# Gated convolution layer, dilated attention layer and final RMS norm

A Trainium2 kernel in Tile, and a series of changes to it. Each change is traced through the code, then its result is given.

Activations lie feature-major, and large products are done as three `F32R` matmuls over a high and a low half made by `split`, `load_w` and `modulate`. Layer 0 normalises `x`, applies `in_proj` with a three-tap convolution, and stores the residual to `x1_d`. Layer 1 writes gates, values and rotated queries and keys to DRAM tiles. Then `stream` walks 192 units of two query blocks, with `pass1` at step t, `flip` 38 steps later and `apply` one step after that, while the `exchange_*` steps merge the softmax statistics of the three rates and `finish` multiplies by the gate. Pools with counted slots hold the tiles, and the tile framework inserts the waits between tracked reads and writes; the last phase projects `y0` and the reloaded `y_d` chunks and applies the final norm.

## The inputs

The reference program's inputs, by name, type and shape:

~~~text
x: float32 [1, 2048, 1024]
c: float32 [1, 1024]
norm_g: float32 [2, 1024]
w_mod: float32 [2, 1024, 3072]
b_mod: float32 [2, 3072]
conv_w_in: float32 [1, 1024, 4096]
conv_k: float32 [1, 3, 1024]
conv_w_out: float32 [1, 1024, 1024]
dil_w_in: float32 [1, 1024, 8192]
dil_w_out: float32 [1, 1024, 1024]
swa_w_in: float32 [0, 1024, 2560]
swa_sink: float32 [0, 16]
swa_w_out: float32 [0, 1024, 1024]
diff_w_in: float32 [0, 1024, 4096]
diff_lambda: float32 [0, 4, 64]
diff_subln_g: float32 [0, 128]
diff_w_out: float32 [0, 1024, 1024]
final_g: float32 [1024]
~~~

## The kernel

This version passes the check below.

~~~python
import concourse.bass as bass
import concourse.tile as tile
from concourse import mybir
from concourse.masks import make_identity
F32 = mybir.dt.float32
F32R = mybir.dt.float32r
AF = mybir.ActivationFunctionType
ALU = mybir.AluOpType
AX = mybir.AxisListType
PSUM = bass.MemoryType.PSUM
DRAM = bass.MemoryType.DRAM
P = 128
S = 2048
D = 1024
KT = D // P
CH = 512
NCH = S // CH
NH = 8
NG = 3
RATES = (1, 4, 16)
EPS = 1e-6
SCALE = 128.0 ** -0.5
C_C, C_G, C_FG, C_B, C_K, C_END = 0, 8, 24, 32, 80, 104
def build(tc, nc, a):
    V, SC, G, PE, SY = nc.vector, nc.scalar, nc.gpsimd, nc.tensor, nc.sync
    const = tc.alloc_tile_pool(name="const", bufs=1)
    dram = tc.alloc_tile_pool(name="dram", bufs=1, space=DRAM)
    x1_d = [dram.tile([P, KT, CH], F32, name=f"x1_d{c}") for c in range(NCH)]
    q_d = [[dram.tile([P, S], F32, name=f"q_d{h}_{g}") for g in range(NG)] for h in range(NH)]
    k_d = [[dram.tile([P, S], F32, name=f"k_d{h}_{g}") for g in range(NG)] for h in range(NH)]
    z_d = [dram.tile([P, S], F32, name=f"z_d{h}") for h in range(NH)]
    v_d = [dram.tile([S, P], F32, name=f"v_d{h}") for h in range(NH)]
    y_d = [dram.tile([P, S], F32, name=f"y_d{h}") for h in range(NH)]
    st_d = [dram.tile([2, NG, S], F32, name=f"st_d{h}") for h in range(NH)]
    al_d = [dram.tile([NG, S], F32, name=f"al_d{h}") for h in range(NH)]
    sm = const.tile([P, C_END], F32, name="sm")
    SY.dma_start(out=sm, in_=a["small"])
    ident = const.tile([P, P], F32, name="ident")
    make_identity(nc, ident)
    ones = const.tile([P, P], F32, name="ones")
    V.memset(ones, 1.0)
    sc = const.tile([P, KT], F32, name="sc")
    SC.activation(out=sc, in_=sm[:, C_C:C_C + KT], func=AF.Silu)
    mod = const.tile([P, 48], F32, name="mod")
    amul = const.tile([P, 2 * KT], F32, name="amul")
    tl = const.tile([P, KT], F32, name="tl")
    ps_mm = tc.alloc_tile_pool(name="ps_mm", bufs=7, space=PSUM)
    ps_s = tc.alloc_tile_pool(name="ps_s", bufs=1, space=PSUM)
    def mod_cols(pool, layer, j0, bufs, kb):
        n = 4 * P
        acc = pool.tile([P, n], F32, name="macc", bufs=1)
        for k0 in range(0, KT, kb):
            w = pool.tile([P, kb, n], F32, name="mw", bufs=bufs)
            SY.dma_start(out=w, in_=a["w_mod"][layer, k0 * P:(k0 + kb) * P, j0 * P:j0 * P + n]
                         .rearrange("(k p) n -> p k n", p=P))
            for i in range(kb):
                kt = k0 + i
                if kt == 0:
                    V.tensor_scalar(out=acc, in0=w[:, i, :], scalar1=sc[:, 0:1], scalar2=None, op0=ALU.mult)
                else:
                    V.scalar_tensor_tensor(out=acc, in0=w[:, i, :], scalar=sc[:, kt:kt + 1], in1=acc,
                                           op0=ALU.mult, op1=ALU.add)
        col = layer * 24 + j0
        ps = ps_mm.tile([P, CH], F32, name="mm")
        for j in range(4):
            PE.transpose(out=ps[:, j * P:(j + 1) * P], in_=acc[:, j * P:(j + 1) * P], identity=ident)
        V.tensor_reduce(out=mod[:, col:col + 4], in_=ps.rearrange("p (j k) -> p j k", k=P),
                        op=ALU.add, axis=AX.X)
        V.tensor_tensor(out=mod[:, col:col + 4], in0=mod[:, col:col + 4],
                        in1=sm[:, C_B + col:C_B + col + 4], op=ALU.add)
        if 8 <= j0 < 16:
            o = layer * KT + j0 - 8
            V.scalar_tensor_tensor(out=amul[:, o:o + 4], in0=mod[:, col:col + 4], scalar=1.0,
                                   in1=sm[:, C_G + o:C_G + o + 4], op0=ALU.add, op1=ALU.mult)
    def load_w(w, raws, src, j0=0, ncol=None):
        ncol = ncol or src.shape[-1]
        n = 1024 // src.shape[-1]
        for k0 in range(0, KT, n):
            raw = raws.tile([P, n, src.shape[-1]], F32, name="wraw", bufs=2)
            sl = slice(k0, k0 + n)
            cl = slice(j0, j0 + src.shape[-1])
            SY.dma_start(out=raw, in_=src[:, sl, :])
            SC.copy(out=w[:, 0, sl, cl], in_=raw)
            G.tensor_tensor(out=w[:, 1, sl, cl], in0=raw, in1=w[:, 0, sl, cl].bitcast(F32), op=ALU.subtract)
    def load_pair(wpool, s0, s1=None):
        w = wpool.tile([P, 2, KT, 2 * P], F32R, name="w", bufs=2)
        load_w(w, wpool, s0)
        if s1 is not None:
            load_w(w, wpool, s1, P)
        return w
    def gemm(ps, lhs, rhs, kts=range(KT), start=True, stop=True):
        n = len(kts)
        for i, kt in enumerate(kts):
            for j, (l, r) in enumerate(((0, 0), (0, 1), (1, 0))):
                PE.matmul(ps, lhs(l, kt), rhs(r, kt), start=start and i == 0 and j == 0,
                          stop=stop and i == n - 1 and j == 2)
    def w_of(w, j=0):
        return lambda l, kt: w[:, l, kt, j * P:(j + 1) * P]
    def h_of(slot, lo=0, n=None):
        hi = lo + (n or slot.shape[-1])
        return lambda r, kt: slot[:, r, kt, lo:hi]
    def split(hi, lo, src):
        SC.copy(out=hi, in_=src)
        V.tensor_tensor(out=lo, in0=src, in1=hi.bitcast(F32), op=ALU.subtract)
    def rstd_pe(pool, xs, n):
        ps = ps_s.tile([P, CH], F32, name="ss")
        for kt, x in enumerate(xs):
            sq = pool.tile([P, CH], F32, name="sq", bufs=2)[:, 0:n]
            SC.activation(out=sq, in_=x, func=AF.Square)
            PE.matmul(ps[:, 0:n], ones, sq, start=kt == 0, stop=kt == KT - 1)
        return rstd_ps(pool, ps, n)
    def rstd_of(pool, acc, n):
        ps = ps_s.tile([P, CH], F32, name="ss")
        PE.matmul(ps[:, 0:n], ones, acc[:, 0:n], start=True, stop=True)
        return rstd_ps(pool, ps, n)
    def rstd_ps(pool, ps, n):
        var = pool.tile([P, CH], F32, name="var", bufs=1)[:, 0:n]
        r = pool.tile([P, CH], F32, name="rstd", bufs=1)[:, 0:n]
        V.tensor_scalar(out=var, in0=ps[:, 0:n], scalar1=1.0 / D, scalar2=EPS, op0=ALU.mult, op1=ALU.add)
        SC.activation(out=r, in_=var, func=AF.Sqrt)
        V.reciprocal(out=r, in_=r)
        V.scalar_tensor_tensor(out=var, in0=var, scalar=-0.5, in1=r, op0=ALU.mult, op1=ALU.mult)
        V.tensor_tensor(out=var, in0=var, in1=r, op=ALU.mult)
        V.scalar_tensor_tensor(out=r, in0=var, scalar=1.5, in1=r, op0=ALU.add, op1=ALU.mult)
        return r
    class SumSq:
        def __init__(self, pool, n):
            self.pool, self.n = pool, n
            self.acc = pool.tile([P, CH], F32, name="acc", bufs=2)[:, 0:n]
            self.first = True
        def add(self, x):
            if self.first:
                SC.activation(out=self.acc, in_=x, func=AF.Square)
                self.first = False
                return
            sq = self.pool.tile([P, CH], F32, name="sq", bufs=1)[:, 0:self.n]
            SC.activation(out=sq, in_=x, func=AF.Square)
            V.tensor_tensor(out=self.acc, in0=self.acc, in1=sq, op=ALU.add)
    def modulate(slot, xs, r, layer):
        for kt in range(KT):
            x = xs[kt]
            o = layer * KT + kt
            am = amul[:, o:o + 1]
            sh = mod[:, layer * 24 + kt:layer * 24 + kt + 1]
            hi, lo = slot[:, 0, kt, :], slot[:, 1, kt, :]
            if kt % 2 == 0:
                V.scalar_tensor_tensor(out=x, in0=x, scalar=am, in1=r, op0=ALU.mult, op1=ALU.mult)
                SC.activation(out=hi, in_=x, func=AF.Identity, bias=sh)
                V.scalar_tensor_tensor(out=lo, in0=x, scalar=sh, in1=hi.bitcast(F32), op0=ALU.add, op1=ALU.subtract)
            else:
                G.tensor_tensor(out=x, in0=x, in1=r, op=ALU.mult)
                V.tensor_scalar(out=x, in0=x, scalar1=am, scalar2=sh, op0=ALU.mult, op1=ALU.add)
                SC.copy(out=hi, in_=x)
                G.tensor_tensor(out=lo, in0=x, in1=hi.bitcast(F32), op=ALU.subtract)
    def load_xs(pool, src, o, n, w=None):
        xs = []
        for kt in range(KT):
            x = pool.tile([P, w or CH], F32, name="xk" if w is None else "xh", bufs=10 if w is None else KT)[:, 0:n]
            SY.dma_start(out=x, in_=src[:, kt, o:o + n])
            xs.append(x)
        return xs
    def norm(pool, slot, xs, layer):
        n = slot.shape[-1]
        s = SumSq(pool, n)
        for x in xs:
            s.add(x)
        modulate(slot, xs, rstd_of(pool, s.acc, n), layer)
    wp = tc.alloc_tile_pool(name="wp", bufs=2, side="right")
    hp = tc.alloc_tile_pool(name="hA", bufs=1, side="right")
    st = tc.alloc_tile_pool(name="st", bufs=1)
    NA = 342
    hA = []
    xs0 = load_xs(st, a["x"], 0, NA)
    r0 = rstd_pe(st, xs0, NA)
    wA = [load_pair(wp, a["w0"][0], a["w0"][1])]
    for j0 in (0, 8, 4, 12):
        mod_cols(st, 0, j0, 3, 2)
    for i in range(3):
        s = hp.tile([P, 2, KT, NA], F32R, name=f"hA{i}")
        if i == 0:
            modulate(s, xs0, r0, 0)
        else:
            xs0 = load_xs(st, a["x"], i * NA, NA)
            modulate(s, xs0, rstd_pe(st, xs0, NA), 0)
        hA.append(s)
    st.release()
    yp = tc.alloc_tile_pool(name="yp", bufs=2)
    bgs = iter([(0, 16), (0, 20), (1, 0), (1, 4), (1, 8), (1, 12), (1, 16), (1, 20)])
    def in_proj(half, hs, ys):
        lp = tc.alloc_tile_pool(name=f"l0{half}", bufs=2)
        T0 = 0 if half == 0 else S // 2
        n_in = [s.shape[-1] for s in hs]
        tot = sum(n_in)
        for e in range(KT):
            t = lp.tile([P, 1028], F32, name="t")
            if half == 0:
                V.memset(t[:, 0:1], 0.0)
                w = wA.pop() if wA else load_pair(wp, a["w0"][4 * e], a["w0"][4 * e + 1])
            else:
                V.tensor_copy(out=t[:, 0:1], in_=tl[:, e:e + 1])
                V.memset(t[:, tot + 1:tot + 2], 0.0)
                w = load_pair(wp, a["w0"][4 * e], a["w0"][4 * e + 1])
            o = 0
            for s, n in zip(hs, n_in):
                pc = ps_mm.tile([P, CH], F32, name="mm")[:, 0:n]
                gemm(pc, w_of(w, 0), h_of(s))
                px = ps_mm.tile([P, CH], F32, name="mm")[:, 0:n]
                gemm(px, w_of(w, 1), h_of(s))
                cg = lp.tile([P, CH], F32, name="cg")[:, 0:n]
                SC.copy(out=cg, in_=pc)
                V.tensor_tensor(out=t[:, 1 + o:1 + o + n], in0=px, in1=cg, op=ALU.mult)
                o += n
            if half == 0:
                V.tensor_copy(out=tl[:, e:e + 1], in_=t[:, S // 2:S // 2 + 1])
            w = load_pair(wp, a["w0"][4 * e + 2], a["w0"][4 * e + 3])
            o = 0
            for s, n in zip(hs, n_in):
                n = min(n, S // 2 - o)
                pz = ps_mm.tile([P, CH], F32, name="mm")[:, 0:n]
                gemm(pz, w_of(w, 0), h_of(s, 0, n))
                pb = ps_mm.tile([P, CH], F32, name="mm")[:, 0:n]
                gemm(pb, w_of(w, 1), h_of(s, 0, n))
                u = lp.tile([P, CH], F32, name="u")[:, 0:n]
                SC.activation(out=u, in_=pz, func=AF.Silu)
                V.tensor_tensor(out=u, in0=pb, in1=u, op=ALU.mult)
                cv = lp.tile([P, CH], F32, name="cv")[:, 0:n]
                kc = [sm[:, C_K + q * KT + e:C_K + q * KT + e + 1] for q in range(3)]
                SC.activation(out=cv, in_=t[:, o:o + n], func=AF.Copy, scale=kc[0])
                V.scalar_tensor_tensor(out=cv, in0=t[:, o + 1:o + 1 + n], scalar=kc[1], in1=cv,
                                       op0=ALU.mult, op1=ALU.add)
                V.scalar_tensor_tensor(out=cv, in0=t[:, o + 2:o + 2 + n], scalar=kc[2], in1=cv,
                                       op0=ALU.mult, op1=ALU.add)
                V.tensor_tensor(out=cv, in0=cv, in1=u, op=ALU.mult)
                for c in range(2):
                    lo, hi = max(o, c * CH), min(o + n, (c + 1) * CH)
                    if lo < hi:
                        sl = slice(lo - c * CH, hi - c * CH)
                        split(ys[c][:, 0, e, sl], ys[c][:, 1, e, sl], cv[:, lo - o:hi - o])
                o += n
            if e % 2:
                mod_cols(lp, *next(bgs), 2, 1)
        lp.release()
    def y_tile():
        return yp.tile([P, 2, KT, CH], F32R, name="y")
    ys = [y_tile(), y_tile()]
    in_proj(0, hA, ys)
    hp.release()
    hp = tc.alloc_tile_pool(name="hB", bufs=2, side="right")
    op = tc.alloc_tile_pool(name="oA", bufs=1)
    hB = []
    for pd in range(KT // 2):
        w = load_pair(wp, a["wo0"][2 * pd], a["wo0"][2 * pd + 1])
        for c in range(2):
            for j in range(2):
                d = 2 * pd + j
                x = op.tile([P, CH], F32, name="xo", bufs=2)
                SY.dma_start(out=x, in_=a["x"][:, d, c * CH:(c + 1) * CH])
                ps = ps_mm.tile([P, CH], F32, name="mm")
                gemm(ps, w_of(w, j), h_of(ys[c]))
                V.scalar_tensor_tensor(out=x, in0=ps, scalar=mod[:, 16 + d:17 + d], in1=x,
                                       op0=ALU.mult, op1=ALU.add)
                SY.dma_start(out=x1_d[c][:, d, :], in_=x)
        if pd < 2:
            s = hp.tile([P, 2, KT, CH], F32R, name="hB")
            norm(op, s, load_xs(op, a["x"], (pd + 2) * CH, CH), 0)
            hB.append(s)
    op.release()
    ys = [y_tile(), y_tile()]
    in_proj(1, hB, ys)
    hp.release()
    hp = tc.alloc_tile_pool(name="hC", bufs=2, side="right")
    op = tc.alloc_tile_pool(name="oB", bufs=1)
    h1 = {}
    for c in (2, 3):
        xs = load_xs(op, a["x"], c * CH, CH)
        ss = SumSq(op, CH)
        for pd in range(KT // 2):
            w = load_pair(wp, a["wo0"][2 * pd], a["wo0"][2 * pd + 1])
            for j in range(2):
                d = 2 * pd + j
                ps = ps_mm.tile([P, CH], F32, name="mm")
                gemm(ps, w_of(w, j), h_of(ys[c - 2]))
                V.scalar_tensor_tensor(out=xs[d], in0=ps, scalar=mod[:, 16 + d:17 + d], in1=xs[d],
                                       op0=ALU.mult, op1=ALU.add)
                SY.dma_start(out=x1_d[c][:, d, :], in_=xs[d])
                ss.add(xs[d])
            if c == 2 and pd in (0, 2):
                cc = pd // 2
                h1[cc] = hp.tile([P, 2, KT, CH], F32R, name="hC")
                for lo in (0, CH // 2):
                    norm(op, h1[cc][:, :, :, lo:lo + CH // 2], load_xs(op, x1_d[cc], lo, CH // 2, CH // 2), 1)
        r = rstd_of(op, ss.acc, CH)
        h1[c] = y_tile()
        modulate(h1[c], xs, r, 1)
    def z_part(w, pr, cs):
        for c in cs:
            for j in range(2):
                ps = ps_mm.tile([P, CH], F32, name="mm")
                gemm(ps, w_of(w, j), h_of(h1[c]))
                zs = op.tile([P, CH], F32, name="xk", bufs=10)
                SC.activation(out=zs, in_=ps, func=AF.Silu)
                SY.dma_start(out=z_d[2 * pr + j][:, c * CH:(c + 1) * CH], in_=zs)
    wz = [load_pair(wp, a["wz"][0], a["wz"][1]), load_pair(wp, a["wz"][2], a["wz"][3])]
    z_part(wz[0], 0, (0, 1, 2))
    z_part(wz[1], 1, (0, 1, 2))
    z_part(wz[0], 0, (3,))
    z_part(wz[1], 1, (3,))
    for pr in (2, 3):
        z_part(load_pair(wp, a["wz"][2 * pr], a["wz"][2 * pr + 1]), pr, range(NCH))
    op.release()
    l1 = tc.alloc_tile_pool(name="l1", bufs=1)
    cos = l1.tile([P, S], F32, name="cos")
    sin = l1.tile([P, S], F32, name="sin")
    SY.dma_start(out=cos, in_=a["cos"])
    SY.dma_start(out=sin, in_=a["sin"])
    l1v = tc.alloc_tile_pool(name="l1v", bufs=1)
    for p in range(NCH):
        w = load_pair(wp, a["wv"][p])
        for c in range(NCH):
            vt = l1v.tile([P, 4, 2 * P], F32, name="vt", bufs=2)
            for tb in range(0, 4, 2):
                ps = ps_mm.tile([P, CH], F32, name="mm")
                for j in range(2):
                    gemm(ps[:, j * 2 * P:(j + 1) * 2 * P], h_of(h1[c], (tb + j) * P, P),
                         lambda l, kt: w[:, l, kt, :])
                SC.copy(out=vt[:, tb:tb + 2, :].rearrange("p t n -> p (t n)"), in_=ps)
            for j in range(2):
                SY.dma_start(out=v_d[2 * p + j][c * CH:(c + 1) * CH, :].rearrange("(t q) e -> q t e", q=P),
                             in_=vt[:, :, j * P:(j + 1) * P])
    l1v.release()
    l1r = tc.alloc_tile_pool(name="l1r", bufs=2)
    for hd in range(NH):
        for g in range(NG):
            r = RATES[g]
            n = CH // r
            u = (hd * NG + g) * 2
            w = load_pair(wp, a["wqk"][u], a["wqk"][u + 1])
            Rs = [l1r.tile([P, S], F32, name=f"R{j}", bufs=1) for j in range(2)]
            for c in (3, 2, 0, 1):
                cs = slice(c * CH, (c + 1) * CH)
                for j in range(2):
                    ps = ps_mm.tile([P, CH], F32, name="mm")
                    gemm(ps, w_of(w, j), h_of(h1[c]))
                    sw = l1r.tile([P, CH], F32, name="sw", bufs=1)
                    SC.copy(out=sw[0:64], in_=ps[64:128])
                    SC.copy(out=sw[64:128], in_=ps[0:64])
                    m1 = l1r.tile([P, CH], F32, name="m1", bufs=1)
                    V.tensor_tensor(out=m1, in0=ps, in1=cos[:, cs], op=ALU.mult)
                    G.tensor_tensor(out=sw, in0=sw, in1=sin[:, cs], op=ALU.mult)
                    V.tensor_tensor(out=Rs[j].rearrange("p (r j) -> p j r", r=r)[:, c * n:(c + 1) * n, :],
                                    in0=m1.rearrange("p (j r) -> p j r", r=r),
                                    in1=sw.rearrange("p (j r) -> p j r", r=r), op=ALU.add)
            SY.dma_start(out=q_d[hd][g], in_=Rs[0])
            SY.dma_start(out=k_d[hd][g], in_=Rs[1])
    l1r.release()
    l1.release()
    yp.release()
    hp.release()
    wp.release()
    ps_s.release()
    ps_mm.release()
    LAG = 38
    UN = 24
    sl2 = tc.alloc_tile_pool(name="sl2", bufs=1)
    qkp = tc.alloc_tile_pool(name="qkp", bufs=2)
    at = tc.alloc_tile_pool(name="at", bufs=2, side="right")
    ps_t = tc.alloc_tile_pool(name="ps_t", bufs=3, space=PSUM)
    ps_o = tc.alloc_tile_pool(name="ps_o", bufs=2, space=PSUM)
    ps_q = tc.alloc_tile_pool(name="ps_q", bufs=3, space=PSUM, side="right")
    mask = at.tile([P, 7 * P], F32, name="mask", bufs=1)
    SY.dma_start(out=mask, in_=a["mask"])
    NB = (16, 4, 1)
    stats, qk, prs, als, vts, zts, Os, po_now, aqs, pts = {}, {}, {}, {}, {}, {}, {}, {}, {}, {}
    def block(g, b):
        res, i = divmod(b, NB[g])
        base = res * (S // RATES[g])
        if g == 2:
            return base, [(base, b)], 6 * P
        last = S // RATES[g] - P
        vi = i if g == 0 else 4 * i + res
        step = 1 if g == 0 else 4
        chunks = [(base + max(0, i * P - 64), vi), (base + min(last, i * P + 64), vi + step)]
        return base + i * P, chunks, (2 if i == 0 else 4 if i == NB[g] - 1 else 0) * P
    def load_qk(hd, g, u):
        if u == 0:
            qk[hd, g] = [qkp.tile([P, S], F32, name=n) for n in ("q", "k")]
            SY.dma_start(out=qk[hd, g][0], in_=q_d[hd][g])
            SY.dma_start(out=qk[hd, g][1], in_=k_d[hd][g])
    def pass1(hd, g, u):
        if u == 0 and g == 0:
            stats[hd] = at.tile([P, NG, 2, 16], F32, name="stat")
        q, k = qk[hd, g]
        stat = stats[hd]
        pq = ps_q.tile([P, 2, 2 * P], F32, name="pq")
        pr = at.tile([P, 2, 2 * P], F32, name="pr", bufs=LAG + 2)
        prs[hd, g, u] = pr
        for j in range(2):
            b = 2 * u + j
            q0, chunks, mcol = block(g, b)
            n = len(chunks) * P
            if n == P or chunks[1][0] - chunks[0][0] == P:
                PE.matmul(pq[:, j, 0:n], q[:, q0:q0 + P], k[:, chunks[0][0]:chunks[0][0] + n], start=True, stop=True)
            else:
                for ci, (kk, _) in enumerate(chunks):
                    PE.matmul(pq[:, j, ci * P:(ci + 1) * P], q[:, q0:q0 + P], k[:, kk:kk + P], start=True, stop=True)
            V.tensor_tensor_reduce(out=pr[:, j, 0:n], in0=pq[:, j, 0:n], in1=mask[:, mcol:mcol + n],
                                   scale=-SCALE, scalar=3.0e38, op0=ALU.add, op1=ALU.min,
                                   accum_out=stat[:, g, 0, b:b + 1])
            SC.activation(out=pr[:, j, 0:n], in_=pr[:, j, 0:n], func=AF.Exp, scale=-1.0,
                          bias=stat[:, g, 0, b:b + 1], accum_out=stat[:, g, 1, b:b + 1])
    def exchange_a(hd):
        stat = stats.pop(hd)
        pst = ps_t.tile([P, 2, 2, P], F32, name="pt").rearrange("p a b q -> p (a b q)")
        PE.transpose(out=pst[0:96, 0:P], in_=stat.rearrange("p g s b -> p (g s b)"), identity=ident)
        sT = at.tile([96, P], F32, name="sT", bufs=1)
        SC.copy(out=sT[0:32].rearrange("p (r a) -> p r a", r=16),
                in_=pst[0:32, 0:P].rearrange("p (a r) -> p r a", r=16))
        SC.copy(out=sT[32:64].rearrange("p (b a) -> p b a", b=4),
                in_=pst[32:64, 0:P].rearrange("p (a b) -> p b a", b=4))
        SC.copy(out=sT[64:96], in_=pst[64:96, 0:P])
        for s_ in range(2):
            SY.dma_start(out=st_d[hd][s_, 0].rearrange("(r i a) -> i r a", r=16, a=8),
                         in_=sT[16 * s_:16 * s_ + 16].rearrange("p (r a) -> p r a", r=16))
            for res in range(4):
                p0 = 32 + 16 * s_ + 4 * res
                SY.dma_start(out=st_d[hd][s_, 1].rearrange("(b r i a) -> r i b a", b=4, r=4, a=32)[res],
                             in_=sT[p0:p0 + 4].rearrange("p (b a) -> p b a", b=4))
            SY.dma_start(out=st_d[hd][s_, 2].rearrange("(r a) -> r a", a=P), in_=sT[64 + 16 * s_:64 + 16 * s_ + 16])
    def exchange_b(hd):
        al = at.tile([P, 2, NG, 16], F32, name="al", bufs=1)
        SY.dma_start(out=al, in_=st_d[hd].rearrange("s g (q t) -> q s g t", t=16))
        nm = at.tile([P, 16], F32, name="nm", bufs=1)
        V.tensor_tensor(out=nm, in0=al[:, 0, 0, :], in1=al[:, 0, 1, :], op=ALU.min)
        V.tensor_tensor(out=nm, in0=nm, in1=al[:, 0, 2, :], op=ALU.min)
        ex = at.tile([P, NG, 16], F32, name="ex", bufs=1)
        for g in range(NG):
            V.tensor_tensor(out=ex[:, g, :], in0=nm, in1=al[:, 0, g, :], op=ALU.subtract)
        SC.activation(out=ex, in_=ex, func=AF.Exp)
        V.tensor_tensor(out=al[:, 1], in0=al[:, 1], in1=ex, op=ALU.mult)
        V.tensor_tensor(out=nm, in0=al[:, 1, 0, :], in1=al[:, 1, 1, :], op=ALU.add)
        V.tensor_tensor(out=nm, in0=nm, in1=al[:, 1, 2, :], op=ALU.add)
        V.reciprocal(out=nm, in_=nm)
        for g in range(NG):
            V.tensor_tensor(out=ex[:, g, :], in0=ex[:, g, :], in1=nm, op=ALU.mult)
        SY.dma_start(out=al_d[hd].rearrange("g (q t) -> q g t", t=16), in_=ex)
    def exchange_c(hd):
        aT = at.tile([16, NG, P], F32, name="aT", bufs=1)
        SY.dma_start(out=aT[:, 0, :].rearrange("p (r a) -> p r a", r=16),
                     in_=al_d[hd][0].rearrange("(r i a) -> i r a", r=16, a=8))
        for res in range(4):
            SY.dma_start(out=aT[4 * res:4 * res + 4, 1, :].rearrange("p (b a) -> p b a", b=4),
                         in_=al_d[hd][1].rearrange("(b r i a) -> r i b a", b=4, r=4, a=32)[res])
        SY.dma_start(out=aT[:, 2, :], in_=al_d[hd][2].rearrange("(r a) -> r a", a=P))
        aQ = at.tile([16, 2, P], F32, name="aQ", bufs=1)
        V.tensor_copy(out=aQ[:, 0, :].rearrange("p (a r) -> p r a", r=16),
                      in_=aT[:, 0, :].rearrange("p (r a) -> p r a", r=16))
        V.tensor_copy(out=aQ[:, 1, :].rearrange("p (a b) -> p b a", b=4),
                      in_=aT[:, 1, :].rearrange("p (b a) -> p b a", b=4))
        aqs[hd] = (aQ, aT)
    def exchange_d(hd):
        aQ, aT = aqs.pop(hd)
        pa = ps_t.tile([P, 2, 2, P], F32, name="pt").rearrange("p a b q -> p (a b q)")
        for g in range(NG):
            PE.transpose(out=pa[:, 16 * g:16 * g + 16], in_=aQ[:, g, :] if g < 2 else aT[:, 2, :],
                         identity=ident[0:16, 0:16])
        als[hd] = at.tile([P, NG * 16], F32, name="alq")
        V.tensor_copy(out=als[hd], in_=pa[:, 0:48])
    def load_v(hd, g, u):
        if u:
            return
        vt = at.tile([P, 20, P], F32, name="v")
        vd = v_d[hd]
        if g == 0:
            SY.dma_start(out=vt[:, 0, :], in_=vd[0:P, :])
            SY.dma_start(out=vt[:, 1:16, :], in_=vd[64:S - 64, :].rearrange("(j q) e -> q j e", q=P))
            SY.dma_start(out=vt[:, 16, :], in_=vd[S - P:S, :])
        elif g == 1:
            va = vt.rearrange("p (j c) e -> p j (c e)", c=4)
            SY.dma_start(out=va[:, 0, :], in_=vd[0:4 * P, :].rearrange("(q c) e -> q (c e)", c=4))
            SY.dma_start(out=va[:, 1:4, :], in_=vd[256:S - 256, :].rearrange("(j q c) e -> q j (c e)", q=P, c=4))
            SY.dma_start(out=va[:, 4, :], in_=vd[S - 4 * P:S, :].rearrange("(q c) e -> q (c e)", c=4))
        else:
            SY.dma_start(out=vt[:, 0:16, :], in_=vd.rearrange("(q c) e -> q c e", c=16))
        vts[hd, g] = vt
    def scale(hd, g, u):
        pr, al = prs[hd, g, u], als[hd]
        n = P if g == 2 else 2 * P
        for j in range(2):
            b = 2 * u + j
            eng = G if j == 0 and u % 2 == 0 else V
            eng.tensor_scalar(out=pr[:, j, 0:n], in0=pr[:, j, 0:n], scalar1=al[:, 16 * g + b:16 * g + b + 1],
                              scalar2=None, op0=ALU.mult)
    def flip(hd, g, u):
        pr = prs.pop((hd, g, u))
        pt = ps_t.tile([P, 2, 2, P], F32, name="pt")
        nc_ = 1 if g == 2 else 2
        for j in range(2):
            for ci in range(nc_):
                PE.transpose(out=pt[:, j, ci, :], in_=pr[:, j, ci * P:(ci + 1) * P], identity=ident)
        ptS = at.tile([P, 2, 2, P], F32, name="ptS", bufs=3)
        if u % 3 == 0:
            V.tensor_copy(out=ptS[:, :, 0:nc_, :], in_=pt[:, :, 0:nc_, :])
        else:
            SC.copy(out=ptS[:, :, 0:nc_, :], in_=pt[:, :, 0:nc_, :])
        pts[hd, g, u] = ptS
    def apply(hd, g, u):
        if u == 0 and g == 0:
            Os[hd] = at.tile([P, S], F32, name="O")
        if u == 0 and g == 2:
            zts[hd] = at.tile([P, S], F32, name="zt", bufs=1)
            SY.dma_start(out=zts[hd], in_=z_d[hd])
        vt, ptS = vts[hd, g], pts.pop((hd, g, u))
        if u % 2 == 0:
            po_now[0] = ps_o.tile([P, 4, P], F32, name="po")
        po = po_now[0]
        for j in range(2):
            b = 2 * u + j
            _, chunks, _ = block(g, b)
            for ci, (_, vc) in enumerate(chunks):
                PE.matmul(po[:, b % 4, :], vt[:, vc, :], ptS[:, j, ci, :], start=ci == 0, stop=ci == len(chunks) - 1)
        if u % 2 == 0:
            return
        b4 = 2 * (u - 1)
        O = Os[hd]
        src = po.rearrange("p b q -> p (b q)")
        if g == 0:
            SC.copy(out=O[:, b4 * P:(b4 + 4) * P], in_=src)
        else:
            n = 4 // NB[g]
            dst = O.rearrange("p (j r) -> p r j", r=RATES[g])[:, b4 // NB[g]:b4 // NB[g] + n, :]
            V.tensor_tensor(out=dst, in0=src.rearrange("p (r j) -> p r j", r=n), in1=dst, op=ALU.add)
    def finish(hd):
        O, zt = Os.pop(hd), zts.pop(hd)
        for c in range(NCH) if hd == NH - 1 else ():
            cs = slice(c * CH, (c + 1) * CH)
            V.tensor_tensor(out=O[:, cs], in0=O[:, cs], in1=zt[:, cs], op=ALU.mult)
            if c == 0:
                split(y0[:, 0, hd, :], y0[:, 1, hd, :], O[:, cs])
        if hd < NH - 1:
            G.tensor_tensor(out=O, in0=O, in1=zt, op=ALU.mult)
            split(y0[:, 0, hd, :], y0[:, 1, hd, :], O[:, 0:CH])
        G.dma_start(out=y_d[hd], in_=O)
    order = [(hd, g, u) for hd in range(NH) for g in range(NG) for u in range(8)]
    def stream(t):
        for what, lag in ((load_qk, -4), (pass1, 0), (load_v, LAG - 8), (scale, LAG - 3), (flip, LAG), (apply, LAG + 1)):
            if 0 <= t - lag < len(order):
                what(*order[t - lag])
        for what, lag in ((exchange_a, 0), (exchange_b, 4), (exchange_c, 8), (exchange_d, 11), (finish, LAG + 3)):
            k = t - (UN - 1) - lag
            if k >= 0 and k % UN == 0 and k // UN < NH:
                what(k // UN)
    y0 = sl2.tile([P, 2, KT, CH], F32R, name="y0")
    for t in range(-4, len(order)):
        stream(t)
    qkp.release()
    ps_q.release()
    wp = tc.alloc_tile_pool(name="wp2", bufs=3)
    ps_m = tc.alloc_tile_pool(name="ps_m", bufs=3, space=PSUM, side="right")
    def wo1(pool, d, bufs):
        w = pool.tile([P, 2, KT, P], F32R, name="wo", bufs=bufs)
        load_w(w, wp, a["wo1"][d])
        return w
    def load_y(slot, pool, c, kts=range(KT)):
        for kt in kts:
            yt = pool.tile([P, CH], F32, name="yt", bufs=1)
            SY.dma_start(out=yt, in_=y_d[kt][:, c * CH:(c + 1) * CH])
            split(slot[:, 0, kt, :], slot[:, 1, kt, :], yt)
    wos = [wo1(wp, d, 3) for d in range(3)]
    early = []
    for t in range(len(order), len(order) + LAG + 4):
        stream(t)
        d, m = divmod(t - len(order), 4)
        if m == 3 and d < 3:
            ps = ps_m.tile([P, CH], F32, name="mo")
            gemm(ps, w_of(wos[d]), h_of(y0), range(KT - 2), stop=False)
            early.append(ps)
    for kt in (KT - 2, KT - 1):
        for d in range(3):
            gemm(early[d], w_of(wos[d]), h_of(y0), [kt], start=False, stop=kt == KT - 1)
    at.release()
    ps_o.release()
    ps_t.release()
    ps_m2 = tc.alloc_tile_pool(name="ps_m2", bufs=4, space=PSUM)
    ps_s = tc.alloc_tile_pool(name="ps_s2", bufs=1, space=PSUM)
    wp3 = tc.alloc_tile_pool(name="wp3", bufs=5, side="right")
    o1 = tc.alloc_tile_pool(name="o1", bufs=2, side="right")
    for d in range(3, KT):
        wos.append(wo1(wp3, d, 5))
    def out_chunk(c, lo, n, y, pre=()):
        xs = load_xs(o1, x1_d[c], lo, n)
        ss = SumSq(o1, n)
        for d in range(KT):
            if d < len(pre):
                ps = pre[d]
            else:
                ps = ps_m2.tile([P, CH], F32, name="mo2")[:, 0:n]
                gemm(ps, w_of(wos[d]), h_of(y, lo, n))
            V.scalar_tensor_tensor(out=xs[d], in0=ps, scalar=mod[:, 40 + d:41 + d], in1=xs[d],
                                   op0=ALU.mult, op1=ALU.add)
            ss.add(xs[d])
        r = rstd_of(o1, ss.acc, n)
        for d in range(KT):
            V.scalar_tensor_tensor(out=xs[d], in0=xs[d], scalar=sm[:, C_FG + d:C_FG + d + 1],
                                   in1=r, op0=ALU.mult, op1=ALU.mult)
            SY.dma_start(out=a["out"][:, d, c * CH + lo:c * CH + lo + n], in_=xs[d])
    out_chunk(0, 0, CH, y0, early)
    for c in range(1, NCH):
        y = o1.tile([P, 2, KT, CH], F32R, name="y1", bufs=2)
        load_y(y, o1, c)
        for lo, n in ([(0, CH)] if c < NCH - 1 else [(0, CH // 2), (CH // 2, CH // 2)]):
            out_chunk(c, lo, n, y)
    for p_ in (o1, wp3, ps_s, ps_m2, ps_m, wp, sl2, dram, const):
        p_.release()
def kernel(x, c, norm_g, w_mod, b_mod, conv_w_in, conv_k, conv_w_out, dil_w_in, dil_w_out,
           swa_w_in, swa_sink, swa_w_out, diff_w_in, diff_lambda, diff_subln_g, diff_w_out, final_g):
    import numpy as np
    import concourse.bacc as bacc
    from concourse.bass_utils import run_bass_kernel_spmd
    con = np.ascontiguousarray
    x, c, norm_g, w_mod, b_mod = (np.asarray(t) for t in (x, c, norm_g, w_mod, b_mod))
    conv_w_in, conv_k, conv_w_out = (np.asarray(t) for t in (conv_w_in, conv_k, conv_w_out))
    dil_w_in, dil_w_out, final_g = (np.asarray(t) for t in (dil_w_in, dil_w_out, final_g))
    def tiles(w, n=P):
        return con(w.reshape(KT, P, -1, n).transpose(2, 1, 0, 3))
    arrays = {}
    arrays["x"] = con(x[0].reshape(S, KT, P).transpose(2, 1, 0))
    cols = np.concatenate([c.reshape(-1, P), norm_g.reshape(-1, P), final_g.reshape(-1, P),
                           b_mod.reshape(-1, P), conv_k.reshape(-1, P)], axis=0)
    arrays["small"] = con(cols.T)
    arrays["w_mod"] = con(w_mod)
    wi = tiles(conv_w_in[0]).reshape(4, KT, P, KT, P)
    arrays["w0"] = con(wi[[1, 2, 3, 0]].transpose(1, 0, 2, 3, 4)).reshape(4 * KT, P, KT, P)
    arrays["wo0"] = tiles(conv_w_out[0])
    wd = tiles(dil_w_in[0])
    wq = wd[0:24].reshape(NG, NH, P, KT, P)
    wk = wd[24:48].reshape(NG, NH, P, KT, P)
    arrays["wqk"] = con(np.stack([wq, wk], axis=2).transpose(1, 0, 2, 3, 4, 5)).reshape(48, P, KT, P)
    arrays["wv"] = tiles(con(dil_w_in[0][:, 6144:7168]), 2 * P)
    arrays["wz"] = con(wd[56:64])
    arrays["wo1"] = tiles(dil_w_out[0])
    inv = (10000.0 ** (-np.arange(0, P, 2, dtype=np.float64) / P)).astype(np.float32)
    ang = np.arange(S, dtype=np.float32)[:, None] * inv[None, :]
    cs, sn = np.cos(ang).T, np.sin(ang).T
    arrays["cos"] = con(np.concatenate([cs, cs], axis=0))
    arrays["sin"] = con(np.concatenate([-sn, sn], axis=0))
    qi = np.arange(P)[:, None]
    ki = np.arange(P)[None, :]
    band = lambda off: np.where(np.abs(ki + off - qi) <= 64, 0.0, -1e30).astype(np.float32)
    left, right, mid = band(-64), band(64), band(0)
    first = np.where(ki < 64, mid, np.float32(-1e30))
    last = np.where(ki >= 64, mid, np.float32(-1e30))
    arrays["mask"] = con(np.concatenate([left, right, first, right, left, last, mid], axis=1))
    nc = bacc.Bacc("TRN2", target_bir_lowering=False, num_devices=1)
    aps = {}
    for n, v in arrays.items():
        aps[n] = nc.dram_tensor(f"in_{n}", v.shape, F32, kind="ExternalInput").ap()
    aps["out"] = nc.dram_tensor("out", (P, KT, S), F32, kind="ExternalOutput").ap()
    with tile.TileContext(nc) as tc:
        build(tc, nc, aps)
    r = run_bass_kernel_spmd(nc, [{f"in_{n}": v for n, v in arrays.items()}], core_ids=[0])
    out = np.asarray(r.results[0]["out"]).reshape(P, KT, S)
    return con(out.transpose(2, 1, 0)).reshape(1, S, D)
~~~

## The check

Each version is built for the chip and then run in the instruction-level simulator with its race detector on. The run must end, and the outputs must be finite and agree with the reference within bounds. A version can fail by a data race (a PSUM bank conflict among them), a semaphore race, a deadlock, NaN or inf, wrong values, a read of memory that it has not written, or a refusal by the build. The simulator fills memory that was never written with NaN and refuses most reads of bytes that still belong to an earlier tile. Tile gives a tile its slot at its first write; tiles of one tag take their slots in the order in which the code first writes them, while other ready work may be reordered; a deadlock over slots is found when the kernel is built.

## Change 1, to the kernel above

~~~diff
--- before.py
+++ after.py
@@ -537,8 +537,9 @@
             if c == 0:
                 split(y0[:, 0, hd, :], y0[:, 1, hd, :], O[:, cs])
         if hd < NH - 1:
-            G.tensor_tensor(out=O, in0=O, in1=zt, op=ALU.mult)
+            V.tensor_tensor(out=O[:, 0:CH], in0=O[:, 0:CH], in1=zt[:, 0:CH], op=ALU.mult)
             split(y0[:, 0, hd, :], y0[:, 1, hd, :], O[:, 0:CH])
+            G.tensor_tensor(out=O[:, CH:], in0=O[:, CH:], in1=zt[:, CH:], op=ALU.mult)
         G.dma_start(out=y_d[hd], in_=O)
     order = [(hd, g, u) for hd in range(NH) for g in range(NG) for u in range(8)]
     def stream(t):
~~~

In `finish`, for every head but the last, the multiply of `O` by `zt` is divided: `V` does columns `0:CH` before `split`, and `G` does the remaining columns after it. Two things are to be checked: whether the two multiplies together cover each column of `O` exactly once before `G.dma_start` stores it to `y_d`, and whether `split` reads only columns of `O` already multiplied.

`O` is a `[P, S]` tile with 2048 columns, and `CH` is 512. For `hd < NH - 1` the `V` line writes columns 0 to 511 and the `G` line on `O[:, CH:]` writes columns 512 to 2047, which is 512 plus 1536 with no overlap. Head 7 skips that branch, and its loop over `range(NCH)` multiplies four chunks of 512. `G.dma_start(out=y_d[hd], in_=O)` stands after all of them, and the framework makes it wait for each tracked writer of `O`. Every column is multiplied once before the store.

`split` receives `O[:, 0:CH]`, which `SC.copy` and then `V.tensor_tensor` read. The only multiply of those columns is the `V` line above the call, so both reads wait for it. The `G` line that follows touches neither these columns nor `y0`. `finish` of head k is traced at step 24k + 64, two steps after the head's last `apply`, so both multiplies take complete sums.

Verdict: it passes the check.

Result: the version passed the check.

## Change 2, to the kernel above

~~~diff
--- before.py
+++ after.py
@@ -531,15 +531,16 @@
             V.tensor_tensor(out=dst, in0=src.rearrange("p (r j) -> p r j", r=n), in1=dst, op=ALU.add)
     def finish(hd):
         O, zt = Os.pop(hd), zts.pop(hd)
-        for c in range(NCH) if hd == NH - 1 else ():
-            cs = slice(c * CH, (c + 1) * CH)
-            V.tensor_tensor(out=O[:, cs], in0=O[:, cs], in1=zt[:, cs], op=ALU.mult)
-            if c == 0:
-                split(y0[:, 0, hd, :], y0[:, 1, hd, :], O[:, cs])
-        if hd < NH - 1:
+        if hd < NH - 2:
             G.tensor_tensor(out=O, in0=O, in1=zt, op=ALU.mult)
-            split(y0[:, 0, hd, :], y0[:, 1, hd, :], O[:, 0:CH])
-        G.dma_start(out=y_d[hd], in_=O)
+            G.dma_start(out=y_d[hd], in_=O)
+        else:
+            for c in range(NCH):
+                cs = slice(c * CH, (c + 1) * CH)
+                V.tensor_tensor(out=O[:, cs], in0=O[:, cs], in1=zt[:, cs], op=ALU.mult)
+                if c == 0:
+                    split(y0[:, 0, hd, :], y0[:, 1, hd, :], O[:, cs])
+            SY.dma_start(out=y_d[hd], in_=O)
     order = [(hd, g, u) for hd in range(NH) for g in range(NG) for u in range(8)]
     def stream(t):
         for what, lag in ((load_qk, -4), (pass1, 0), (load_v, LAG - 8), (scale, LAG - 3), (flip, LAG), (apply, LAG + 1)):
@@ -565,6 +566,7 @@
             yt = pool.tile([P, CH], F32, name="yt", bufs=1)
             SY.dma_start(out=yt, in_=y_d[kt][:, c * CH:(c + 1) * CH])
             split(slot[:, 0, kt, :], slot[:, 1, kt, :], yt)
+    load_y(y0, at, 0, range(KT - 2))
     wos = [wo1(wp, d, 3) for d in range(3)]
     early = []
     for t in range(len(order), len(order) + LAG + 4):
~~~

The change stops `finish` writing `y0` for heads below `NH - 2`, fills those slices later with `load_y` from `y_d`, and stores the last two heads through `SY`. Two things are to be checked: whether `finish` has issued the `y_d` stores of heads 0 to 5 before `load_y` reads them, and whether `at` has room for the added `yt` slot beside the other live pools.

`order` has 8 × 3 × 8 = 192 units, and `finish` of head k falls at step 64 + 24k. Heads 0 to 5 give steps 64 to 184, inside the loop that ends at step 191, and `load_y(y0, at, 0, range(KT - 2))` stands after that loop. The `y_d` tiles are tracked, so each load waits for its head's store. The `gemm` calls at steps 195, 199 and 203 read slices 0 to 5 of `y0`, which `load_y` fills. Slices 6 and 7 come from `split` at steps 208 and 232, before the `gemm` calls on `[kt]`.

Per partition `at` needs 141,568 bytes, 81,920 of them for `pr`, and `yt` adds 2,048. `const` holds 1,760, `y0` 32,768, and `wp2` 32,768, as much as the released `qkp`. The sum is 210,912 bytes. The Trainium skill's SBUF page gives about 208 KiB usable, 212,992 bytes, so `yt` fits. Its one slot is refilled after both reads in `split`.

Verdict: it passes the check.

Result: the version passed the check.

## Change 3, on top of change 2

~~~diff
--- before.py
+++ after.py
@@ -566,7 +566,6 @@
             yt = pool.tile([P, CH], F32, name="yt", bufs=1)
             SY.dma_start(out=yt, in_=y_d[kt][:, c * CH:(c + 1) * CH])
             split(slot[:, 0, kt, :], slot[:, 1, kt, :], yt)
-    load_y(y0, at, 0, range(KT - 2))
     wos = [wo1(wp, d, 3) for d in range(3)]
     early = []
     for t in range(len(order), len(order) + LAG + 4):
~~~

The change deletes the `load_y` call that filled `y0` for the first `KT - 2` heads before the output weights are loaded. Two things are to be checked: whether each head's slice of `y0` that `gemm` reads still has a write before that read, and whether `y_d` holds every head's columns before the later `load_y` calls for the remaining chunks read them.

In the second loop `gemm(ps, w_of(wos[d]), h_of(y0), range(KT - 2), stop=False)` reads slices 0 to 5 of `y0` at steps 195, 199 and 203. In the version it starts from, `finish` calls `split` into `y0` only in its `else` branch, for heads 6 and 7, at steps 208 and 232. Heads 0 to 5 take `if hd < NH - 2`, which multiplies `O` and stores it to `y_d`. With the `load_y` line gone, slices 0 to 5 have no writer.

The `y_d` side is complete. All eight heads store a full `[P, S]` tile, and `load_y` for chunks 1 to 3 follows the last `finish`.

The `gemm` for `d` = 0 therefore reads `y0[:, 0, 0, :]` unwritten. `sl2` stands on the left above `const`, where `yp` stood, and `y0` takes 32,768 bytes, the size of one `y` slot. Those bytes still belong to a `y` tile with layer 1 activations, so the simulator refuses the read; a chip would multiply stale data.

Verdict: it reads memory that it has not written, or goes out of bounds.

Result: the version read memory that it had not written, or went out of bounds.

~~~text
RuntimeError: Attempt to read data for sbuf tensor y0_16414 (id: 1179) accessed memory that's potentially conflicting with
  - y_6941 (line 244, 
~~~
